# A change to a kernel

A Trainium2 kernel in Tile for eight cores. Each change is traced through the code before it is run; then its result is given, and at the end why.

## The inputs

From the reference program:

~~~python
D_MODEL = 1024
BATCH = 1
SEQ = 256
DEPTH = 2
GRID_W = 64
CTX_LEN = 256
HEAD_DIM = 64
ROPE_FREQS = HEAD_DIM // 4
ROPE_THETA = 10000.0
Q_BLOCK = 128
EPS = 1e-6
ATTN_SCALE = HEAD_DIM ** -0.5
FOURIER_GROUP_DIM = 64
FOURIER_GROUPS = (3 * D_MODEL // 8) // FOURIER_GROUP_DIM
FOURIER_WIDTH = FOURIER_GROUPS * FOURIER_GROUP_DIM
DIFF_HEADS = D_MODEL // 256
DIFF_QK_WIDTH = DIFF_HEADS * 2 * HEAD_DIM
DIFF_V_DIM = 2 * HEAD_DIM
DIFF_V_WIDTH = DIFF_HEADS * DIFF_V_DIM
GQA_Q_HEADS = D_MODEL // 128
GQA_GROUP = 4
GQA_KV_HEADS = GQA_Q_HEADS // GQA_GROUP
GQA_Q_WIDTH = GQA_Q_HEADS * HEAD_DIM
GQA_KV_WIDTH = GQA_KV_HEADS * HEAD_DIM
CONV_WIDTH = 3 * D_MODEL // 8
CONV_KERNEL = 31
N_BRANCHES = 4
D_FF = 4 * D_MODEL
N_MOD = 6
KV_SIZES = (DIFF_QK_WIDTH, DIFF_V_WIDTH, GQA_KV_WIDTH, GQA_KV_WIDTH)
REST_SIZES = (FOURIER_WIDTH, DIFF_QK_WIDTH, GQA_Q_WIDTH, 2 * CONV_WIDTH, N_BRANCHES * D_MODEL)
KV_COLS = sum(KV_SIZES)
IN_COLS = KV_COLS + sum(REST_SIZES)
~~~

The reference program's inputs, by name, type and shape, before any split over the cores:

~~~text
x: bfloat16 [1, 256, 1024]
c: bfloat16 [1, 1024]
ctx: bfloat16 [1, 256, 1024]
c_ctx: bfloat16 [1024]
w_mod: bfloat16 [2, 1024, 6144]
b_mod: bfloat16 [2, 6144]
g_pre_mix: bfloat16 [2, 1024]
g_post_mix: bfloat16 [2, 1024]
g_pre_mlp: bfloat16 [2, 1024]
g_post_mlp: bfloat16 [2, 1024]
w_in: bfloat16 [2, 1024, 7552]
q_norm: bfloat16 [2, 64]
k_norm: bfloat16 [2, 64]
diff_lambda: bfloat16 [2, 4, 64]
diff_subln: bfloat16 [2, 128]
conv_dw: bfloat16 [2, 31, 384]
conv_dw_bias: bfloat16 [2, 384]
conv_ln_g: bfloat16 [2, 384]
conv_ln_b: bfloat16 [2, 384]
w_br_fourier: bfloat16 [2, 384, 1024]
w_br_diff: bfloat16 [2, 512, 1024]
w_br_gqa: bfloat16 [2, 512, 1024]
w_br_conv: bfloat16 [2, 384, 1024]
w_out: bfloat16 [2, 1024, 1024]
w_ff1: bfloat16 [2, 1024, 4096]
w_ff2: bfloat16 [2, 4096, 1024]
~~~

## The kernel

This version passes the check below. Parts that the changes do not touch are left out, as marked.

~~~python
import contextlib
import math
import numpy as np
import ml_dtypes
from concourse import mybir
import concourse.bass as bass
BF = mybir.dt.bfloat16
H = mybir.dt.float16
F32 = mybir.dt.float32
A = mybir.ActivationFunctionType
ALU = mybir.AluOpType
AX = mybir.AxisListType
G8 = [list(range(8))]
# ... lines 14 to 61 left out
def kernel(tc, ins, outs):
# ... lines 63 to 70 left out
    def dep(frm, to, sync=False):
        tc.add_manual_dep(
            frm.ins, to.ins.name,
            mybir.DependencyInfo(mybir.DependencyClass.Sync if sync else mybir.DependencyClass.NoSync, mybir.DependencyReason.DATA),
            reason="order",
        )
    with tc.tile_pool(name="w", bufs=1) as wp, tc.tile_pool(name="act", bufs=1) as ap_, \
            tc.tile_pool(name="tmp", bufs=2) as tp, tc.tile_pool(name="sm", bufs=4) as sp, \
            tc.tile_pool(name="psA", bufs=4, space=bass.MemoryType.PSUM) as psA, \
            tc.tile_pool(name="psB", bufs=2, space=bass.MemoryType.PSUM) as psB, \
            tc.tile_pool(name="psC", bufs=2, space=bass.MemoryType.PSUM) as psC, contextlib.ExitStack() as ctx_:
        last_mm = {}
        ctx_.enter_context(tc.manual_schedule(engines={mybir.EngineType.PE}))
        def group(key, ps, pairs):
            n = len(pairs)
            first = last = None
            for i, (l, r) in enumerate(pairs):
                last = nc.tensor.matmul(ps, l, r, start=(i == 0), stop=(i == n - 1))
                if first is None:
                    first = last
            if key is not None:
                if key in last_mm:
                    dep(first, last_mm[key])
                last_mm[key] = last
            return last
        uid = [0]
        def U(s):
            uid[0] += 1
            return f"{s}_{uid[0]}"
        def bankA(dt=F32, n=512):
            return psA.tile([128, n], dt, name=U("psA"), tag="A")
        def bankB(dt=F32, n=512):
            return psB.tile([128, n], dt, name=U("psB"), tag="B")
        def bankC(dt=F32, n=512):
            return psC.tile([128, n], dt, name=U("psC"), tag="C")
        eps_t = ap_.tile([128, 1], F32, name="eps_t")
        nc.vector.memset(eps_t[:], EPS)
        epsf = ap_.tile([128, 1], F32, name="epsf")
        nc.vector.memset(epsf[:], EPS / 256)
        one_t = ap_.tile([128, 1], F32, name="one_t")
        nc.vector.memset(one_t[:], 1.0)
        st1 = ap_.tile([128, 128], BF, name="st1")
        st2 = ap_.tile([128, 128], BF, name="st2")
        st3 = ap_.tile([128, 128], BF, name="st3")
# ... lines 115 to 117 left out
        cc_raw = ap_.tile([128, 2], BF, name="cc_raw")
        nc.sync.dma_start(out=cc_raw[:, 0:1], in_=ins["c"][0].rearrange("(p o) -> p o", o=1))
        nc.sync.dma_start(out=cc_raw[:, 1:2], in_=ins["c_ctx"][:].rearrange("(p o) -> p o", o=1))
        wm = [None, None]
        def load_wm(l, eng, split):
            t = wp.tile([128, 6144], BF, name=f"wm{l}", tag="wm")
            wm[l] = t
            r = []
            for a, b in split:
                r.append(eng.dma_start(out=t[:, a:b], in_=ins["w_mod"][l][:, a:b]))
            return r
        wmt = wp.tile([128, 6144], BF, name="wm0", tag="wm")
        wm[0] = wmt
        nc.sync.dma_start(out=wmt[:, 0:2048], in_=ins["w_mod"][0][:, 0:2048])
        xin = {}
        xin_all = wp.tile([128, 4, 1024], BF, name="xin_all", tag="w2")
        for s in ("x", "ctx"):
            for i in range(2):
                t = xin_all[:, len(xin), :]
                nc.sync.dma_start(out=t, in_=ins[s][0, i * 128:(i + 1) * 128, :])
                xin[s, i] = t
        identb = ap_.tile([128, 128], BF, name="identb")
        nc.scalar.dma_start(out=identb[:], in_=idb_d[:, :])
        nc.scalar.dma_start(out=st1[0:96, :], in_=ins["b_mod"].rearrange("l (c p) -> (l c) p", p=128))
        nc.scalar.dma_start(out=st1[96:112, :], in_=ins["g_pre_mix"].rearrange("l (c p) -> (l c) p", p=128))
        cb = ap_.tile([128, 4, 128], H, name="cb")
        nc.scalar.dma_start(out=cb[:], in_=cb_d[:, :].rearrange("p (a b) -> p a b", a=4))
        ident, rotP, blk, ones = [cb[:, i, :] for i in range(4)]
        for l in range(2):
            nc.gpsimd.dma_start(out=st3[64 + 32 * l:64 + 32 * l + 31, 0:48], in_=ins["conv_dw"][l])
            nc.gpsimd.dma_start(out=st3[64 + 32 * l:64 + 32 * l + 30, 64:112], in_=ins["conv_dw"][l, 1:31, :])
        nc.gpsimd.dma_start(out=st2[48:50, 0:64], in_=ins["q_norm"][:, :])
        nc.gpsimd.dma_start(out=st2[48:50, 64:128], in_=ins["k_norm"][:, :])
# ... lines 151 to 154 left out
        own = ap_.tile([64, 1024], BF, name="own")
        lvt = ap_.tile([128, 2, 4, 64], BF, name="lvt")
        def late_params():
            def ld(out, in_):
                dep(nc.gpsimd.dma_start(out=out, in_=in_), gate[0])
            ld(st2[52:54, 0:48], ins["conv_dw_bias"][:, :])
            ld(st2[54:56, 0:48], ins["conv_ln_g"][:, :])
            ld(st2[56:58, 0:48], ins["conv_ln_b"][:, :])
            ld(st2[50:52, :], ins["diff_subln"][:, :])
            ld(st2[0:16, :], ins["g_post_mix"].rearrange("l (c p) -> (l c) p", p=128))
            ld(st2[16:32, :], ins["g_pre_mlp"].rearrange("l (c p) -> (l c) p", p=128))
            ld(st2[32:48, :], ins["g_post_mlp"].rearrange("l (c p) -> (l c) p", p=128))
            ld(lvt[:].rearrange("p l a d -> p (l a d)"), ins["diff_lambda"].rearrange("l a d -> (l a d)").partition_broadcast(128))
            ld(own[0:32, :], ins["x"][0, bass.ds(pid * 32, 32), :])
            ld(own[32:64, :], ins["ctx"][0, bass.ds(pid * 32, 32), :])
        W = {}
        chain = []
# ... lines 172 to 184 stand in the diff
            def ld(name, offs, width, total):
                t = wp.tile([128, 8, total], BF, name=f"{name}{l}", tag=name)
                W[name, l] = t
                for dst, o in offs:
                    eng.dma_start(out=t[:, :, dst:dst + width], in_=wi[:, bass.ds(o, width)].rearrange("(k p) f -> p k f", p=128))
                return t
            t3 = wp.tile([128, 8, 112], BF, name=f"wc{l}", tag="wc")
            W["wc", l] = t3
            nc.gpsimd.memset(t3[:, :, 48:64], 0.0)
            eng.dma_start(out=t3[:, :, 0:48], in_=wi[:, bass.ds(2688 + pid * 48, 48)].rearrange("(k p) f -> p k f", p=128))
            eng.dma_start(out=t3[:, :, 64:112], in_=wi[:, bass.ds(3072 + pid * 48, 48)].rearrange("(k p) f -> p k f", p=128))
# ... lines 196 to 198 left out
            t = wp.tile([128, 8, 256], BF, name=f"wtok{l}", tag="wtok")
            W["wtok", l] = t
# ... lines 201 to 203 left out
            t2 = wp.tile([128, 8, 128], BF, name=f"wg{l}", tag="wg")
            W["wg", l] = t2
# ... lines 206 to 208 left out
        def load_wgt(l, eng):
            wi = ins["w_in"][l]
            t4 = wp.tile([128, 8, 4, 128], BF, name=f"wgt{l}", tag="wgt")
            W["wgt", l] = t4
            for b in range(4):
                eng.dma_start(out=t4[:, :, b, :], in_=wi[:, bass.ds(3456 + b * 1024 + pid * 128, 128)].rearrange("(k p) f -> p k f", p=128))
        def load_br(l, eng):
            t = wp.tile([128, 4, 128], BF, name=f"wbd{l}", tag="wbd")
            W["wbd", l] = t
            eng.dma_start(out=t[:], in_=ins["w_br_diff"][l].rearrange("(k p) f -> p k f", p=128))
            t = wp.tile([128, 8, 128], BF, name=f"wbgf{l}", tag="wbgf")
            W["wbgf", l] = t
            eng.dma_start(out=t[0:64, :, :], in_=ins["w_br_gqa"][l].rearrange("(k p) f -> p k f", p=64))
            eng.dma_start(out=t[64:128, 0:6, :], in_=ins["w_br_fourier"][l].rearrange("(k p) f -> p k f", p=64))
            t = wp.tile([48, 8, 128], BF, name=f"wbc{l}", tag="wbc")
            W["wbc", l] = t
            eng.dma_start(out=t[:], in_=ins["w_br_conv"][l].rearrange("(k p) f -> p k f", p=48))
            t = wp.tile([128, 1024], BF, name=f"wo{l}", tag="wo")
            W["wo", l] = t
            eng.dma_start(out=t[:], in_=ins["w_out"][l])
        def load_ff(l, eng):
            t = wp.tile([128, 8, 512], BF, name=f"w1{l}", tag="w1")
            W["w1", l] = t
            eng.dma_start(out=t[:], in_=ins["w_ff1"][l].rearrange("(k p) f -> p k f", p=128))
            t = wp.tile([128, 4, 1024], BF, name=f"w2{l}", tag="w2")
            W["w2", l] = t
            eng.dma_start(out=t[:], in_=ins["w_ff2"][l].rearrange("(k p) f -> p k f", p=128))
        def gather(src, dst, pattern, stream, xns=3500):
            with tc.collective(replica_groups=G8, shared_outs=[dst], sems=1, stream=stream) as cc:
                (recv,) = cc.sems
# ... lines 239 to 249 stand in the diff
        nc.vector.tensor_scalar(cm[:], cc_raw[:], -40.0, None, op0=ALU.max)
        nc.scalar.activation(ce[:], cm[:], A.Exp, scale=-1.0)
        nc.vector.tensor_scalar(ce[:], ce[:], 1.0, None, op0=ALU.add)
        nc.vector.reciprocal(ce[:], ce[:])
        nc.vector.tensor_tensor(csil[:], ce[:], cc_raw[:], op=ALU.mult)
        mods = [ap_.tile([128, 48, 2], F32, name=f"mods{l}") for l in range(2)]
        def mod_part(l, c0, c1, stream):
            n = c1 - c0
            ps = bankC()
            for c in range(c0, c1):
                nc.tensor.matmul(ps[:, 2 * (c - c0):2 * (c - c0) + 2], wm[l][:, c * 128:(c + 1) * 128], csil[:], start=True, stop=True)
            src = ap_.tile([128, 2 * n], F32, name=U("msrc"))
            nc.vector.tensor_copy(src[:], ps[:, 0:2 * n])
            dst = ap_.tile([128, 8, 2 * n], F32, name=U("mdst"))
            trig = gather(src[:], dst[:], "R p f -> S p R f", stream, 5000)
            def fin():
                red = ap_.tile([128, 2 * n], F32, name=U("mred"))
                nc.vector.reduce_sum(red[:], dst[:].rearrange("p r f -> p f r"), axis=AX.X)
                nc.vector.tensor_tensor(mods[l][:, c0:c1, :], red[:].rearrange("p (c s) -> p c s", s=2), bmod[l][:, c0:c1].unsqueeze(2).to_broadcast([128, n, 2]), op=ALU.add)
            return trig, fin
        SH1, G1, GX1, SH2, G2, GX2 = {}, {}, {}, {}, {}, {}
        SI = {"x": 0, "ctx": 1}
        def mod_first(l):
            for s in ("x", "ctx"):
                si = SI[s]
                SH1[l, s] = mods[l][:, 0:8, si]
                t = ap_.tile([128, 8], F32, name=f"G1{l}{s}")
                nc.vector.scalar_tensor_tensor(t[:], mods[l][:, 8:16, si], 1.0, gpm[l], op0=ALU.add, op1=ALU.mult)
                G1[l, s] = t[:]
        def mod_rest(l, streams=("x", "ctx")):
            for s in streams:
                si = SI[s]
                t = ap_.tile([128, 8], F32, name=f"GX1{l}{s}")
                nc.vector.tensor_tensor(t[:], mods[l][:, 16:24, si], gpo[l], op=ALU.mult)
                GX1[l, s] = t[:]
                SH2[l, s] = mods[l][:, 24:32, si]
                t = ap_.tile([128, 8], F32, name=f"G2{l}{s}")
                nc.vector.scalar_tensor_tensor(t[:], mods[l][:, 32:40, si], 1.0, gpl[l], op0=ALU.add, op1=ALU.mult)
                G2[l, s] = t[:]
                t = ap_.tile([128, 8], F32, name=f"GX2{l}{s}")
                nc.vector.tensor_tensor(t[:], mods[l][:, 40:48, si], gpol[l], op=ALU.mult)
                GX2[l, s] = t[:]
# ... lines 292 to 294 left out
        def to_cols(st, pv):
            ps = bankC(BF, 128)
            nc.tensor.transpose(ps[:], st[:], identb[:])
            nc.vector.tensor_copy(pv[:], ps[:])
        bmod = [pv1[:, 48 * l:48 * l + 48] for l in range(2)]
        gpm = [pv1[:, 96 + 8 * l:104 + 8 * l] for l in range(2)]
        mod_trig, mod_fin = mod_part(0, 0, 16, "m")
        gate.append(mod_trig)
        late_params()
        to_cols(st1, pv1)
# ... lines 305 to 320 stand in the diff
                nc.scalar.activation(junk[:], xin[s, i], A.Square, accum_out=ssq[:, j:j + 1])
            jj = slice(2 * si, 2 * si + 2)
            nc.scalar.activation(rst[:, jj], ssq[:, jj], A.Ln, scale=1.0 / 1024, bias=eps_t[:])
            nc.scalar.activation(rst[:, jj], rst[:, jj], A.Exp, scale=-0.5)
            rhi = tp.tile([128, 2], H, name=U("rhi"), tag="rhi")
# ... lines 326 to 344 stand in the diff
                o = t[:, c, :]
                i_ = xnT[s][:, c, :]
                if c % 2 == 0:
# ... lines 348 to 353 stand in the diff
        ENG.dma_start(out=cs256[:], in_=cs256_d[:, :].rearrange("(k p) f -> p k f", p=128))
        ENG.dma_start(out=cs64[:], in_=cs64_d[:, :])
        xres = {}
        lam_init = [0.8 - 0.6 * math.exp(-0.3 * l) for l in range(2)]
        gpo = [pv2[:, 8 * l:8 * l + 8] for l in range(2)]
        gpl = [pv2[:, 16 + 8 * l:24 + 8 * l] for l in range(2)]
        gpol = [pv2[:, 32 + 8 * l:40 + 8 * l] for l in range(2)]
        qkn = [pv2[:, 48 + l:49 + l] for l in range(2)]
        dwb = [pv2[0:48, 52 + l:53 + l] for l in range(2)]
        lng = [pv2[0:48, 54 + l:55 + l] for l in range(2)]
# ... lines 364 to 368 left out
        def conv_weights(l):
            if l == 0:
                to_cols(st3, pv3)
            t = cdg[l]
            base = 64 + 32 * l
            for p0 in (0, 64):
                nc.vector.tensor_tensor(t[p0:p0 + 48, :, :], ident[p0:p0 + 48, p0:p0 + 48].unsqueeze(1).to_broadcast([48, 16, 48]),
                                        pv3[p0:p0 + 48, base:base + 32].rearrange("p (i two) -> p i two", two=2)[:, :, 0].unsqueeze(2).to_broadcast([48, 16, 48]), op=ALU.mult)
        def more_params():
            to_cols(st2, pv2)
            for l in range(2):
                t = ap_.tile([128, 1], F32, name=f"subl{l}")
                nc.vector.tensor_scalar(t[:], pv2[:, 50 + l:51 + l], 1.0 - lam_init[l], None, op0=ALU.mult)
                subl.append(t)
                t = ap_.tile([48, 1], F32, name=f"dwb16{l}")
                nc.vector.tensor_scalar(t[:], dwb[l], 1.0 / 16, None, op0=ALU.mult)
                dwb16.append(t[:])
        def lambdas():
# ... lines 387 to 392 left out
            nc.scalar.activation(le[:], ls[:], A.Exp)
            for l in range(2):
                t = ap_.tile([128, 1], F32, name=f"nlam{l}")
                nc.vector.tensor_tensor(t[:], le[:, 2 * l + 1:2 * l + 2], le[:, 2 * l:2 * l + 1], op=ALU.subtract)
                nc.vector.tensor_scalar(t[:], t[:], -lam_init[l], None, op0=ALU.add)
                nlam.append(t)
        def residual():
            pso = bankC(BF, 512)
            for c in range(8):
                nc.tensor.transpose(pso[:, c * 64:(c + 1) * 64], own[:, c * 128:(c + 1) * 128], identb[0:64, 0:64])
            pov = pso[:].rearrange("p (c s t) -> p c s t", c=8, s=2)
            for si, s in enumerate(("x", "ctx")):
                t = ap_.tile([128, 8, 32], F32, name=f"xres0{s}")
                nc.vector.tensor_copy(t[:], pov[:, :, si, :])
                xres[s] = t
        def sigmoid_from(out, in_, shape, scale=1.0, tagp="sg"):
            m = tp.tile(shape, F32, name=U("sgm"), tag=tagp + "m", bufs=2 if tagp == "gt" else 1)
            nc.vector.tensor_scalar(m[:], in_, -40.0, None, op0=ALU.max)
            nc.scalar.activation(m[:], m[:], A.Exp, scale=-1.0)
            nc.scalar.activation(m[:], m[:], A.Ln, bias=one_t[0:shape[0], :])
            nc.scalar.activation(out, m[:], A.Exp, scale=-1.0)
        KV = {}
        def rhs(l, s, c):
            return hT[l, s][:, c, :]
        def kv_tiles(l):
            dk = ap_.tile([128, 512], H, name=f"dk{l}", tag="dk", bufs=2)
            gk = ap_.tile([64, 512], H, name=f"gk{l}", tag="gk", bufs=2)
            v = ap_.tile([128, 4, 192], H, name=f"v{l}", tag="v", bufs=2)
# ... lines 421 to 427 stand in the diff
            group(None, ps[:, 0:256], [(W["wdk", l][:, c, :], rhs(l, s, c)) for c in range(8)])
            if s == "ctx":
                nc.scalar.activation(dk[:, 256:512], ps[:, 0:256], A.Copy)
                return
            kb = tp.tile([128, 256], H, name=U("kb"), tag="kb")
            nc.scalar.activation(kb[:], ps[:, 0:256], A.Copy)
            T_["dk", l] = (ps, kb)
        def p_dk2(l):
            ps, kb = T_["dk", l]
            dk = KV[l][0]
            ps2 = bankC()
            nc.tensor.matmul(ps2[:, 0:256], rotP, kb[:], start=True, stop=True)
            t1 = tp.tile([128, 256], F32, name=U("t1"), tag="t1")
            nc.vector.tensor_tensor(t1[:], ps[:, 0:256], rope[:, 0, :], op=ALU.mult)
            t2 = tp.tile([128, 256], F32, name=U("t2"), tag="t2")
            nc.vector.tensor_tensor(t2[:], ps2[:, 0:256], rope[:, 1, :], op=ALU.mult)
            nc.vector.tensor_tensor(dk[:, 0:256], t1[:], t2[:], op=ALU.add)
        def p_tok(l, s, kvonly=False):
# ... lines 446 to 448 left out
            ps = bankA()
            pv = ps[:].rearrange("p (i f) -> p i f", i=2)
            key = U("tok")
            for i in range(2):
                group(key, pv[:, i, 0:nw], [(hT[l, s][:, c, i * 128:(i + 1) * 128], W["wtok", l][:, c, 0:nw]) for c in range(8)])
# ... lines 454 to 458 left out
        def p_wg(l, s):
            ps = bankA()
            qk = ps[:, 0:256]
            group(None, qk, [(W["wg", l][:, c, :], rhs(l, s, c)) for c in range(8)])
            sq = tp.tile([128, 256], H, name=U("gsq"), tag="gsq")
            nc.scalar.activation(sq[:], qk, A.Square, scale=1.0 / 16)
            a = None
            if s == "x":
                a = tp.tile([128, 256], H, name=U("ga"), tag="ga")
                nc.scalar.activation(a[:], qk, A.Identity, scale=qkn[l], bias=0.0)
            T_["wg", l, s] = (ps, sq, a)
        def p_wg2(l, s, kvonly=False):
            ps, sq, a = T_["wg", l, s]
# ... lines 472 to 474 left out
            nc.tensor.matmul(ps3[:, 0:256], blk, sq[:], start=True, stop=True)
            r = tp.tile([128, 256], F32, name=U("gr"), tag="gr")
            nc.scalar.activation(r[:], ps3[:, 0:256], A.Ln, scale=256.0 / 64, bias=eps_t[:])
            nc.scalar.activation(r[:], r[:], A.Exp, scale=-0.5)
# ... lines 479 to 481 left out
            if s == "ctx":
# ... lines 483 to 485 left out
            else:
# ... lines 487 to 492 left out
                nc.vector.tensor_tensor(t1[:], t1[:], t2[:], op=ALU.add)
# ... lines 494 to 496 left out
        def p_dq(l, s):
            hq = tp.tile([128, 8, 128], H, name=U("hq"), tag="hq", bufs=1)
            nc.vector.tensor_copy(hq[:], hT[l, s][:, :, bass.ds(half * 128, 128)])
            ps = bankA()
            group(None, ps[:, 0:128], [(W["wdq", l][:, c, :], hq[:, c, :]) for c in range(8)])
            if s == "ctx":
                dq = tp.tile([128, 128], H, name=U("dq"), tag="dq")
                nc.scalar.activation(dq[:], ps[:, 0:128], A.Copy)
                T_["dq", l, s] = dq
            else:
                qb = tp.tile([128, 128], H, name=U("qb"), tag="qb")
                nc.scalar.activation(qb[:], ps[:, 0:128], A.Copy)
                T_["dqp", l] = (ps, qb)
        def p_dq2(l):
            ps, qb = T_["dqp", l]
            dq = tp.tile([128, 128], H, name=U("dq"), tag="dq")
            ps2 = bankC()
            nc.tensor.matmul(ps2[:, 0:128], rotP, qb[:], start=True, stop=True)
            t1 = tp.tile([128, 128], F32, name=U("q1"), tag="t1")
            nc.vector.tensor_tensor(t1[:], ps[:, 0:128], ropeh[:, 0, :], op=ALU.mult)
            t2 = tp.tile([128, 128], F32, name=U("q2"), tag="t2")
            nc.vector.tensor_tensor(t2[:], ps2[:, 0:128], ropeh[:, 1, :], op=ALU.mult)
            nc.vector.tensor_tensor(dq[:], t1[:], t2[:], op=ALU.add)
            T_["dq", l, "x"] = dq
        YC = {}
        def c_glu(l, s):
            ps = bankA()
            g = ps[0:112, 0:256]
            group(None, g, [(W["wc", l][:, c, :], rhs(l, s, c)) for c in range(8)])
            sg = tp.tile([48, 256], F32, name=U("cvs"), tag="cvs", bufs=1)
            sigmoid_from(sg[:], ps[64:112, 0:256], [48, 256], tagp="cv")
            vv = tp.tile([112, 288], H, name=U("vv"), tag="vv")
            nc.gpsimd.memset(vv[:], 0.0)
            nc.vector.tensor_tensor(vv[0:48, 15:271], ps[0:48, 0:256], sg[:], op=ALU.mult)
            nc.vector.tensor_tensor(vv[64:112, 14:270], ps[0:48, 0:256], sg[:], op=ALU.mult)
            T_["vv", l, s] = vv
        def c_taps(l, s):
            vv = T_["vv", l, s]
            pc = bankA()
            y = pc[0:48, 0:256]
            group(None, y, [(cdg[l][:, i, :], vv[:, 2 * i:2 * i + 256]) for i in range(16)])
            yb = tp.tile([48, 256], H, name=U("yb"), tag="yb")
            nc.scalar.activation(yb[:], y, A.Identity, bias=dwb[l])
            ysq = tp.tile([48, 256], H, name=U("ysq"), tag="ysq")
            nc.scalar.activation(ysq[:], y, A.Square, scale=1.0 / 16, bias=dwb16[l])
            T_["yb", l, s] = (yb, ysq)
        def c_stat(l, s):
            yb, ysq = T_["yb", l, s]
            pst = bankC()
            for i in range(2):
                nc.tensor.matmul(pst[:, 2 * i:2 * i + 1], yb[:, i * 128:(i + 1) * 128], ones[0:48, 0:1], start=True, stop=True)
                nc.tensor.matmul(pst[:, 2 * i + 1:2 * i + 2], ysq[:, i * 128:(i + 1) * 128], ones[0:48, 0:1], start=True, stop=True)
            st = tp.tile([128, 4], F32, name=U("cst"), tag="cst")
            nc.vector.tensor_copy(st[:], pst[:, 0:4])
            std = tp.tile([128, 8, 4], F32, name=U("cstd"), tag="cstd")
            gather(st[:], std[:], "R p f -> S p R f", "c" + s, 6000)
            T_["std", l, s] = std
        def c_ln(l, s):
# ... lines 555 to 572 left out
        def c_out(l, s):
            abf, abl = T_["abf", l, s]
            yb = T_["yb", l, s][0]
            pb = bankC()
            key = U("cb")
# ... lines 578 to 589 left out
            dst = tp.tile([48, 8, 256], H, name=U("ycd"), tag="ycd")
# ... lines 591 to 598 left out
        def f_a(l, s):
            u = U_F[l, s]
            ps = bankA()
            group(None, ps[0:64, :], [(u[:, i, :], cs256[:, i, :]) for i in range(2)])
            a = tp.tile([64, 512], H, name=U("fa"), tag="fa")
            nc.scalar.activation(a[:], ps[0:64, :], A.Copy)
            T_["fa", l, s] = a
        def f_b(l, s):
            a = T_["fa", l, s]
            y1 = y1_tile(l, s)
            ps2 = bankC()
            group(None, ps2[64:128, 0:256], [(cs64[:, 64 * i:64 * i + 64], a[:, 256 * i:256 * i + 256]) for i in range(2)])
            nc.scalar.activation(y1[64:128, 128:384], ps2[64:128, 0:256], A.Copy)
# ... lines 612 to 656 left out
        def a_gt(l, s):
            nk = keys_of(s)[1]
            nt = nk // 128
            pT = tp.tile([128, 4, 256], H, name=U("pT"), tag="pT", bufs=1)
            for i in range(2):
                p = T_["pT", l, s][i]
                pt = bankC(H, 512)
                for t in range(nt):
                    nc.tensor.transpose(pt[:, t * 128:(t + 1) * 128], p[:, t * 128:(t + 1) * 128], ident)
# ... lines 666 to 669 left out
                else:
                    nc.scalar.activation(o, i_, A.Copy)
            T_["gT", l, s] = pT
        def a_dv(l, s):
# ... lines 674 to 676 left out
            po = bankB()
            o = po[:, 0:128]
            group(None, o, [(v[:, t0 + t, 0:128], aT[:, t * 128:(t + 1) * 128]) for t in range(nk // 128)])
            osq = tp.tile([128, 128], BF, name=U("osq"), tag="osq")
            nc.scalar.activation(osq[:], o, A.Square)
            T_["do", l, s] = (o, osq)
        def a_gv(l, s):
# ... lines 684 to 687 left out
            po = bankB()
            group(None, po[0:64, 0:256], [(v[:, t0 + t, 128:192], pT[:, t, :]) for t in range(nk // 128)])
            nc.scalar.activation(y1[0:64, 128:384], po[0:64, 0:256], A.Copy)
        def a_dn(l, s):
# ... lines 692 to 696 left out
            nc.scalar.activation(rr[:], pn[:, 0:128], A.Ln, scale=1.0 / 128, bias=eps_t[:])
            nc.scalar.activation(rr[:], rr[:], A.Exp, scale=-0.5)
            nc.vector.scalar_tensor_tensor(y1[:, 0:128], o, subl[l][:], rr[:], op0=ALU.mult, op1=ALU.mult)
            dst = tp.tile([128, 8, 384], H, name=U("y1d"), tag="y1d")
            gather(y1[:], dst[:], "R p f -> S p R f", s, 6000)
            YS[l, s] = dst
        SG = {}
        def gates(l, s, h):
            if h == 0:
                SG[l, s] = tp.tile([128, 4, 256], H, name=U("sgt"), tag="sgt")
            sg = SG[l, s]
            b0 = 2 * h
            ps = bankA()
            key = U("gt")
            for b in range(2):
                group(key, ps[:, b * 256:(b + 1) * 256], [(W["wgt", l][:, c, b0 + b, :], rhs(l, s, c)) for c in range(8)])
            sigmoid_from(sg[:, b0:b0 + 2, :].rearrange("p b t -> p (b t)"), ps[:], [128, 512], tagp="gt")
        def m_att(l, s):
            d = YS[l, s]
            z1 = bankA()
            z2 = bankA()
            k1, k2 = U("z"), U("z")
            gf = W["wbgf", l]
# ... lines 720 to 724 left out
            group(k1, z1[:, 256:512], [(W["wbd", l][:, h, :], d[:, 2 * h:2 * h + 2, 0:128]) for h in range(4)])
            m1 = tp.tile([128, 512], H, name=U("m1"), tag="m1")
            nc.vector.tensor_tensor(m1[:], z1[:], SG[l, s][:, 0:2, :].rearrange("p b t -> p (b t)"), op=ALU.mult)
            T_["m", l, s] = (z2, k2, m1)
        def m_conv(l, s):
            z2, k2, m1 = T_["m", l, s]
            yc = YC[l, s]
            group(k2, z2[:, 256:512], [(W["wbc", l][:, r, :], yc[:, r, :]) for r in range(8)])
            m2 = tp.tile([128, 512], H, name=U("m2"), tag="m2", bufs=1)
            nc.vector.tensor_tensor(m2[:], z2[:], SG[l, s][:, 2:4, :].rearrange("p b t -> p (b t)"), op=ALU.mult)
            nc.vector.tensor_tensor(m1[:], m1[:], m2[:], op=ALU.add)
# ... lines 736 to 823 stand in the diff
        p_dq(0, X)
        c_taps(0, X)
        p_wg2(0, X)
        c_glu(0, C)
        p_dq2(0)
        c_stat(0, X)
        p_dk(0, C)
        p_tok(0, C)
        p_wg(0, C)
        lambdas()
# ... lines 834 to 911 stand in the diff
        p_tok(1, C, True)
        p_wg(1, C)
        a_ds(1, X)
        p_wg2(1, C, True)
        gates(1, X, 1)
        a_gs(1, X)
        c_ln(1, X)
        c_out(1, X)
        a_dt(1, X)
        a_gt(1, X)
        a_dv(1, X)
        a_gv(1, X)
        a_dn(1, X)
# ... lines 925 to 941 stand in the diff
~~~

## The check

Each version is built for the chip and then run in the instruction-level simulator with its race detector on. The run must end, and the outputs must be finite and agree with the reference within bounds. A version can fail by a data race, a semaphore race, a deadlock, NaN or inf, wrong values, a read of memory that it has not written, or a refusal by the build. The simulator fills memory that was never written with NaN and refuses most reads of bytes that still belong to an earlier tile. Tile gives a tile its slot at its first write; tiles of one tag take their slots in the order in which the code first writes them, while other ready work may be reordered; a deadlock over slots is found when the kernel is built.

## Change 1, to the kernel above

~~~diff
--- before.py
+++ after.py
@@ -172,13 +172,16 @@
         class Eng:
             def dma_start(self, out, in_):
                 i = nc.sync.dma_start(out=out, in_=in_)
-                if len(chain) >= 2:
-                    dep(i, chain[-2], sync=True)
+                if len(chain) >= depth[0]:
+                    dep(i, chain[-depth[0]], sync=True)
                 elif gate:
                     dep(i, gate[0], sync=False)
+                if hold:
+                    dep(i, hold[0], sync=True)
+                    hold.clear()
                 chain.append(i)
                 return i
-        gate = []
+        gate, hold, depth = [], [], [4]
         ENG = Eng()
         def load_win(l, eng):
             wi = ins["w_in"][l]
@@ -239,11 +242,14 @@
                 inc = cc.remote_dma_broadcast_einops(dst, src, remote_sem=recv, repeat=pattern)
                 cc.wait_inc(recv, inc, acquire=[dst], expected_ns=xns)
                 return cc.last_trigger
-        def rscatter(src, dst, pattern, stream):
-            with tc.collective(replica_groups=G8, shared_outs=[dst], shared_ins=[src], sems=1, stream=stream) as cc:
+        def exchange(src, dst, stream):
+            with tc.collective(replica_groups=G8, shared_outs=[dst], sems=1, stream=stream) as cc:
                 (recv,) = cc.sems
-                inc = cc.remote_dma_broadcast_einops(dst, src, remote_sem=recv, reduce=pattern, op=ALU.add)
-                cc.wait_inc(recv, inc, acquire=[dst], acquire_for_writing=[src], expected_ns=3500)
+                inc = cc.remote_dma_broadcast_einops(dst, src, remote_sem=recv, rearrange="R p S f -> S p R f")
+                cc.wait_inc(recv, inc, acquire=[dst], expected_ns=3000)
+        T_ = {}
+        start_ = contextlib.ExitStack()
+        start_.enter_context(tc.manual_schedule(engines={mybir.EngineType.DVE, mybir.EngineType.Activation}))
         csil = ap_.tile([128, 2], H, name="csil")
         ce = ap_.tile([128, 2], F32, name="ce")
         cm = ap_.tile([128, 2], F32, name="cm")
@@ -305,16 +311,17 @@
         hT = {}
         ssq = ap_.tile([128, 4], F32, name="ssq")
         rst = ap_.tile([128, 4], F32, name="rst")
-        xnT = {}
-        for si, s in enumerate(("x", "ctx")):
-            pst = []
+        xnT, xps = {}, {}
+        def x_tr(s):
+            xps[s] = []
             for hf in range(2):
                 ps = bankA(BF, 1024)
-                pst.append(ps)
+                xps[s].append(ps)
                 for i in range(2):
                     for c in range(4):
                         nc.tensor.transpose(ps[:, c * 256 + i * 128:c * 256 + i * 128 + 128], xin[s, i][:, (4 * hf + c) * 128:(4 * hf + c + 1) * 128], identb[:])
-            hl = []
+        def x_rms(s):
+            si = SI[s]
             for i in range(2):
                 j = 2 * si + i
                 junk = wp.tile([128, 1024], H, name=U("junk"), tag="wo")
@@ -326,19 +333,19 @@
             nc.vector.tensor_copy(rhi[:], rst[:, jj])
             rlo = tp.tile([128, 2], H, name=U("rlo"), tag="rlo")
             nc.vector.tensor_tensor(rlo[:], rst[:, jj], rhi[:], op=ALU.subtract)
+            T_["rhl", s] = (rhi, rlo)
+        def x_norm(s):
             rb = bankC()
             key = U("rb")
             for i in range(2):
-                group(key, rb[:, i * 128:i * 128 + 128], [(h_[:, i:i + 1].to_broadcast([128, 128]), ident) for h_ in (rhi, rlo)])
+                group(key, rb[:, i * 128:i * 128 + 128], [(h_[:, i:i + 1].to_broadcast([128, 128]), ident) for h_ in T_["rhl", s]])
             rbs = tp.tile([128, 256], F32, name=U("rbs"), tag="rbs", bufs=1)
             nc.scalar.activation(rbs[:], rb[:, 0:256], A.Copy)
-            t = wp.tile([128, 8, 256], F32, name=f"xnT{s}", tag="w1" if s == "x" else "wgt")
+            t = wp.tile([128, 8, 256], F32, name=f"xnT{s}", tag="w1")
             xnT[s] = t
             for hf in range(2):
-                nc.vector.tensor_tensor(t[:, 4 * hf:4 * hf + 4, :], pst[hf][:].rearrange("p (c t) -> p c t", c=4), rbs[:].unsqueeze(1).to_broadcast([128, 4, 256]), op=ALU.mult)
-        mod_fin()
-        mod_first(0)
-        for s in ("x", "ctx"):
+                nc.vector.tensor_tensor(t[:, 4 * hf:4 * hf + 4, :], xps[s][hf][:].rearrange("p (c t) -> p c t", c=4), rbs[:].unsqueeze(1).to_broadcast([128, 4, 256]), op=ALU.mult)
+        def x_mod(s):
             t = ap_.tile([128, 8, 256], H, name=f"hT0{s}", tag=f"hT{s}")
             hT[0, s] = t
             for c in range(8):
@@ -348,6 +355,15 @@
                     nc.vector.tensor_scalar(o, i_, G1[0, s][:, c:c + 1], SH1[0, s][:, c:c + 1], op0=ALU.mult, op1=ALU.add)
                 else:
                     nc.scalar.activation(o, i_, A.Identity, scale=G1[0, s][:, c:c + 1], bias=SH1[0, s][:, c:c + 1])
+        x_tr("x")
+        x_rms("x")
+        x_norm("x")
+        mod_fin()
+        mod_first(0)
+        x_mod("x")
+        start_.close()
+        x_tr("ctx")
+        x_rms("ctx")
         load_win(0, ENG)
         load_wgt(0, ENG)
         nc.vector.tensor_copy(ropeh[:], rope[:, :, bass.ds(half * 128, 128)])
@@ -421,7 +437,6 @@
             KV[l] = (dk, gk, v)
         QS = {}
         U_F = {}
-        T_ = {}
         def p_dk(l, s):
             dk, gk, v = KV[l]
             ps = bankA()
@@ -736,88 +751,99 @@
             mg = tp.tile([128, 256], H, name=U("mg"), tag="mg")
             nc.vector.tensor_tensor(mg[:], m1[:, 0:256], m1[:, 256:512], op=ALU.add)
             T_["mg", l, s] = mg
-        def m_out(l, s):
-            mg = T_["mg", l, s]
-            src = tp.tile([128, 8, 256], H, name=U("osrc"), tag="rsrc")
-            for c0 in range(0, 8, 2):
+        def send(s, hf, groups):
+            src = tp.tile([128, 8, 128], H, name=U("osrc"), tag="rsrc", bufs=4)
+            for k in range(2):
                 ps = bankA()
                 key = U("o")
                 for c in range(2):
-                    group(key, ps[:, c * 256:(c + 1) * 256], [(W["wo", l][:, (c0 + c) * 128:(c0 + c + 1) * 128], mg[:])])
-                out = src[:, c0:c0 + 2, :].rearrange("p c t -> p (c t)")
-                if c0 % 4 == 0:
-                    nc.scalar.activation(out, ps[:], A.Copy)
+                    group(key, ps[:, c * 256:(c + 1) * 256], groups(4 * hf + 2 * k + c))
+                out = src[:, :, 64 * k:64 * k + 64].rearrange("p s (c t) -> p c s t", c=2)
+                in_ = ps[:].rearrange("p (c s t) -> p c s t", c=2, s=8)
+                if k == 0:
+                    nc.scalar.activation(out, in_, A.Copy)
                 else:
-                    nc.vector.tensor_copy(out, ps[:])
-            z = tp.tile([128, 8, 32], H, name=U("oz"), tag="rz")
-            rscatter(src[:], z[:], "R p c (S t) -> S p c t", s)
-            T_["z", s] = z
+                    nc.vector.tensor_copy(out, in_)
+            z = tp.tile([128, 8, 128], H, name=U("oz"), tag="rz", bufs=4)
+            exchange(src[:], z[:], s)
+            T_["z", s, hf] = z
+        def m_out(l, s):
+            mg = T_["mg", l, s]
+            for hf in range(2):
+                send(s, hf, lambda c: [(W["wo", l][:, c * 128:(c + 1) * 128], mg[:])])
         def bc(v):
             return v.unsqueeze(2).to_broadcast([128, 8, 32])
-        def rms_bcast(src, tag, eps=None):
-            sq = tp.tile([128, 8, 32], BF, name=U("nsq"), tag=tag + "sq")
-            nc.scalar.activation(sq[:], src, A.Square)
+        def ssum(sq):
             ps = bankC()
             group(None, ps[:, 0:32], [(ones, sq[:, c, :]) for c in range(8)])
-            r = tp.tile([128, 32], F32, name=U("nr"), tag=tag + "r")
-            nc.scalar.activation(r[:], ps[:, 0:32], A.Ln, scale=1.0 / 1024, bias=(eps or eps_t)[:])
+            return ps
+        def rstd(ps, eps):
+            r = tp.tile([128, 32], F32, name=U("nr"), tag="nr")
+            nc.scalar.activation(r[:], ps[:, 0:32], A.Ln, scale=1.0 / 1024, bias=eps[:])
             nc.scalar.activation(r[:], r[:], A.Exp, scale=-0.5)
             return r[:].unsqueeze(1).to_broadcast([128, 8, 32])
-        def add_branch(s, z, gx, eps=None):
-            r = rms_bcast(z[:], "pa", eps)
+        def x_sum(s, gx):
+            ps = bankB()
+            key = U("xs")
+            for hf in range(2):
+                z = T_["z", s, hf]
+                group(key, ps[:, 128 * hf:128 * hf + 128], [(ident, z[:, r, :]) for r in range(8)])
+            zz = ps[:, 0:256].rearrange("p (c t) -> p c t", c=8)
+            sq = tp.tile([128, 8, 32], BF, name=U("nsq"), tag="nsq")
+            nc.scalar.activation(sq[:], zz, A.Square)
             t = tp.tile([128, 8, 32], F32, name=U("nt"), tag="nt")
-            nc.vector.tensor_tensor(t[:], z[:], bc(gx), op=ALU.mult)
+            nc.vector.tensor_tensor(t[:], zz, bc(gx), op=ALU.mult)
+            T_["xs", s] = (sq, t)
+        def x_add(s, eps, last=False):
+            sq, t = T_["xs", s]
+            r = rstd(ssum(sq), eps)
             nc.vector.tensor_tensor(t[:], t[:], r, op=ALU.mult)
-            xn = tp.tile([128, 8, 32], F32, name=U("xn"), tag="xn" + s)
+            if last:
+                xn = tp.tile([128, 8, 32], BF, name=U("xb"), tag="xb")
+            else:
+                xn = tp.tile([128, 8, 32], F32, name=U("xn"), tag="xn" + s)
             nc.vector.tensor_tensor(xn[:], t[:], xres[s][:], op=ALU.add)
             xres[s] = xn
-        def renorm(s, g, sh, name):
+            if not last:
+                sq = tp.tile([128, 8, 32], BF, name=U("nsq"), tag="nsq")
+                nc.scalar.activation(sq[:], xn[:], A.Square)
+                T_["xs2", s] = sq
+        def x_nrm(s, g, sh, name):
             x = xres[s]
-            r = rms_bcast(x[:], "pb")
             t = tp.tile([128, 8, 32], F32, name=U("ht"), tag="nt")
             nc.vector.tensor_tensor(t[:], x[:], bc(g), op=ALU.mult)
+            r = rstd(ssum(T_["xs2", s]), eps_t)
             nc.vector.tensor_tensor(t[:], t[:], r, op=ALU.mult)
             h = tp.tile([128, 8, 32], H, name=U("hsrc"), tag="hsrc")
             nc.vector.tensor_tensor(h[:], t[:], bc(sh), op=ALU.add)
-            dst = ap_.tile([128, 8, 256], H, name=U(name), tag=name + s)
+            dst = ap_.tile([128, 8, 256], H, name=U(name), tag="hT" + s)
             gather(h[:], dst[:].rearrange("p c (r t) -> p c r t", t=32), "R p c t -> S p c R t", s)
             return dst
-        def m_ff1(l, s, h):
-            f = tp.tile([128, 4, 256], H, name=U("ff"), tag="ff")
-            for q0 in range(0, 4, 2):
-                ps = bankA()
-                key = U("f1")
-                for q in range(2):
-                    group(key, ps[:, q * 256:(q + 1) * 256], [(W["w1", l][:, c, (q0 + q) * 128:(q0 + q + 1) * 128], h[:, c, :]) for c in range(8)])
-                rl = tp.tile([128, 512], H, name=U("rl"), tag="rl")
-                nc.scalar.activation(rl[:], ps[:], A.Relu, scale=0.25)
-                nc.vector.tensor_tensor(f[:, q0:q0 + 2, :].rearrange("p q t -> p (q t)"), rl[:], rl[:], op=ALU.mult)
-            T_["ff", s] = f
-        def m_ff2(l, s):
+        def m_ff1(l, s, hf):
+            h = hT["m", l, s]
+            if hf == 0:
+                T_["ff", s] = tp.tile([128, 4, 256], H, name=U("ff"), tag="ff")
             f = T_["ff", s]
-            src = tp.tile([128, 8, 256], H, name=U("fsrc"), tag="rsrc")
-            for c0 in range(0, 8, 2):
-                ps = bankA()
-                key = U("f2")
-                for c in range(2):
-                    group(key, ps[:, c * 256:(c + 1) * 256], [(W["w2", l][:, q, (c0 + c) * 128:(c0 + c + 1) * 128], f[:, q, :]) for q in range(4)])
-                out = src[:, c0:c0 + 2, :].rearrange("p c t -> p (c t)")
-                if c0 % 4 == 0:
-                    nc.scalar.activation(out, ps[:], A.Copy)
-                else:
-                    nc.vector.tensor_copy(out, ps[:])
-            z = tp.tile([128, 8, 32], H, name=U("fz"), tag="rz")
-            rscatter(src[:], z[:], "R p c (S t) -> S p c t", s)
-            T_["z", s] = z
-        def post_mix(l, s):
-            add_branch(s, T_["z", s], GX1[l, s])
-            hT["m", l, s] = renorm(s, G2[l, s], SH2[l, s], "hm")
+            q0 = 2 * hf
+            ps = bankA()
+            key = U("f1")
+            for q in range(2):
+                group(key, ps[:, q * 256:(q + 1) * 256], [(W["w1", l][:, c, (q0 + q) * 128:(q0 + q + 1) * 128], h[:, c, :]) for c in range(8)])
+            rl = tp.tile([128, 512], H, name=U("rl"), tag="rl")
+            nc.scalar.activation(rl[:], ps[:], A.Relu, scale=0.25)
+            nc.vector.tensor_tensor(f[:, q0:q0 + 2, :].rearrange("p q t -> p (q t)"), rl[:], rl[:], op=ALU.mult)
+            return ps
+        def m_ff2(l, s, hf):
+            f = T_["ff", s]
+            send(s, hf, lambda c: [(W["w2", l][:, q, c * 128:(c + 1) * 128], f[:, q, :]) for q in range(4)])
         X, C = "x", "ctx"
         kv_tiles(0)
         c_glu(0, X)
         conv_weights(0)
         p_dk(0, X)
+        x_norm(C)
         p_tok(0, X)
+        x_mod(C)
         p_dk2(0)
         more_params()
         p_wg(0, X)
@@ -834,78 +860,90 @@
         c_taps(0, C)
         p_wg2(0, C)
         f_a(0, X)
+        c_stat(0, C)
         a_ds(0, X)
-        c_stat(0, C)
+        f_b(0, X)
         a_gs(0, X)
-        f_b(0, X)
         gates(0, X, 0)
+        p_dq(0, C)
         a_dt(0, X)
-        p_dq(0, C)
+        c_ln(0, X)
+        c_out(0, X)
         a_gt(0, X)
         a_dv(0, X)
-        c_ln(0, X)
-        c_out(0, X)
+        gates(0, X, 1)
         a_gv(0, X)
         a_dn(0, X)
-        gates(0, X, 1)
+        depth[0] = 2
+        load_br(0, ENG)
+        ENG.dma_start(out=wmt[:, 2048:6144], in_=ins["w_mod"][0][:, 2048:6144])
+        load_ff(0, ENG)
+        load_win(1, ENG)
         a_ds(0, C)
         a_gs(0, C)
         f_a(0, C)
-        load_br(0, ENG)
-        ENG.dma_start(out=wmt[:, 2048:6144], in_=ins["w_mod"][0][:, 2048:6144])
-        load_ff(0, ENG)
-        residual()
+        c_ln(0, C)
+        c_out(0, C)
+        gates(0, C, 0)
         f_b(0, C)
         a_dt(0, C)
         a_gt(0, C)
-        gates(0, C, 0)
+        residual()
         a_dv(0, C)
         a_gv(0, C)
-        c_ln(0, C)
-        c_out(0, C)
         a_dn(0, C)
         m_att(0, X)
         m_conv(0, X)
+        _, fin = mod_part(0, 16, 48, "m")
+        m_out(0, X)
         gates(0, C, 1)
-        m_out(0, X)
-        _, fin = mod_part(0, 16, 48, "m")
-        m_att(0, C)
-        m_conv(0, C)
-        load_win(1, ENG)
-        load_wgt(1, ENG)
         fin()
         mod_rest(0)
+        m_att(0, C)
+        x_sum(X, GX1[0, X])
+        m_conv(0, C)
+        x_add(X, eps_t)
         m_out(0, C)
-        load_wm(1, ENG, [(0, 6144)])
+        x_nrm_ = x_nrm
+        hT["m", 0, X] = x_nrm(X, G2[0, X], SH2[0, X], "hm")
+        conv_weights(1)
+        x_sum(C, GX1[0, C])
+        x_add(C, eps_t)
+        first = m_ff1(0, X, 0)
+        hT["m", 0, C] = x_nrm(C, G2[0, C], SH2[0, C], "hm")
+        m_ff1(0, X, 1)
+        m_ff2(0, X, 0)
+        m_ff2(0, X, 1)
+        load_wm(1, ENG, [(0, 3072), (3072, 6144)])
+        load_wgt(1, ENG)
         load_br(1, ENG)
-        post_mix(0, X)
-        conv_weights(1)
+        m_ff1(0, C, 0)
+        m_ff1(0, C, 1)
+        x_sum(X, GX2[0, X])
         _, fin = mod_part(1, 0, 48, "m")
-        m_ff1(0, X, hT["m", 0, X])
-        post_mix(0, C)
-        m_ff2(0, X)
-        m_ff1(0, C, hT["m", 0, C])
-        m_ff2(0, C)
+        m_ff2(0, C, 0)
+        x_add(X, epsf)
+        m_ff2(0, C, 1)
         fin()
         mod_first(1)
         mod_rest(1, (X,))
         load_ff(1, ENG)
-        for s in (X, C):
-            add_branch(s, T_["z", s], GX2[0, s], epsf)
-            hT[1, s] = renorm(s, G1[1, s], SH1[1, s], "hT")
-            if s == X:
-                kv_tiles(1)
-                c_glu(1, X)
-                p_dk(1, X)
-                p_tok(1, X)
-                p_dk2(1)
-                p_wg(1, X)
-                c_taps(1, X)
-                p_dq(1, X)
-                p_wg2(1, X)
-                c_stat(1, X)
-                p_dq2(1)
-                f_a(1, X)
+        hT[1, X] = x_nrm(X, G1[1, X], SH1[1, X], "hT")
+        kv_tiles(1)
+        x_sum(C, GX2[0, C])
+        x_add(C, epsf)
+        c_glu(1, X)
+        hT[1, C] = x_nrm(C, G1[1, C], SH1[1, C], "hT")
+        p_dk(1, X)
+        p_tok(1, X)
+        p_dk2(1)
+        p_wg(1, X)
+        c_taps(1, X)
+        p_dq(1, X)
+        p_wg2(1, X)
+        c_stat(1, X)
+        p_dq2(1)
+        f_a(1, X)
         gates(1, X, 0)
         f_b(1, X)
         p_dk(1, C)
@@ -925,17 +963,22 @@
         m_att(1, X)
         m_conv(1, X)
         m_out(1, X)
-        post_mix(1, X)
-        m_ff1(1, X, hT["m", 1, X])
-        m_ff2(1, X)
-        add_branch(X, T_["z", X], GX2[1, X], epsf)
-        xb = tp.tile([128, 8, 32], BF, name="xb")
-        nc.vector.tensor_copy(xb[:], xres["x"][:])
+        x_sum(X, GX1[1, X])
+        x_add(X, eps_t)
+        hT["m", 1, X] = x_nrm(X, G2[1, X], SH2[1, X], "hm")
+        m_ff1(1, X, 0)
+        m_ff1(1, X, 1)
+        m_ff2(1, X, 0)
+        m_ff2(1, X, 1)
+        x_sum(X, GX2[1, X])
+        x_add(X, epsf, last=True)
+        xb = xres[X]
         ps = bankC(BF, 1024)
         for c in range(8):
             nc.tensor.transpose(ps[0:32, c * 128:(c + 1) * 128], xb[:, c, :], identb[:])
         ob = tp.tile([32, 1024], BF, name="ob", bufs=1)
-        nc.vector.tensor_copy(ob[:], ps[0:32, :])
+        nc.vector.tensor_copy(ob[:, 0:512], ps[0:32, 0:512])
+        nc.scalar.activation(ob[:, 512:1024], ps[0:32, 512:1024], A.Copy)
         od = wp.tile([32, 8, 1024], BF, name="od", tag="wm")
         gather(ob[:], od[:], "R p f -> S p R f", "x")
         nc.sync.dma_start(out=outs[0][0].rearrange("(r t) d -> t r d", t=32), in_=od[:])
~~~

### Trace

1. The diff, in order.
 - `Eng`: DMA chain depth becomes `depth[0]` (4, later 2); a `hold` list is added.
 - `rscatter` (remote reduce) becomes `exchange` (remote rearrange, no `shared_ins`). `T_` moves up; a manual DVE and Activation schedule opens.
 - The input norm splits into `x_tr`, `x_rms`, `x_norm`, `x_mod`; both `xnT` tiles use tag `w1`; the ctx half is deferred.
 - `send` uses `rsrc` and `rz` at 4 bufs, halves of 128 columns; `x_sum` sums on the PE in a bankB tile.
 - `x_add`, `x_nrm` share tags `nsq`, `nr`, `nt`; the normed gather lands in tag `hT`+s.
 - The layer order and load order change; the final output copy is split between DVE and ACT.

2. Names. `depth`, `hold` and `gate` are locals of `kernel`, bound before the first `dma_start` through `ENG`. Trips of the chain: DMAs 1 to 4 see `len(chain)` 0..3 and take `elif gate`; `mod_trig` is appended before `load_win(0, ENG)`. The fifth waits on `chain[-4]`, the first. After `depth[0] = 2` each waits on the second before it. `hold` is never filled, so that branch is dead. All edges point backwards.

3. Is `T_` bound before use? `T_["rhl", s] = (rhi, rlo)` is the first write, and `T_ = {}` now precedes it; the later `T_ = {}`, which would have erased it, is removed.

4. Manual start region. DVE order as written: csil steps, the `mod_part` copy, `to_cols(st1)`, rhi/rlo, the `x_norm` products, the `mod_fin` reduce, `mod_first`, `x_mod`. PE order: mod matmuls, st1 transpose, x transposes, rb. Every operand comes from an instruction written earlier, so the operands alone form no cycle among the three in-order queues. `start_` opens inside `ctx_` and closes first.

5. Can bankA (4 slots) starve? `x_tr("x")` takes 2, freed by `x_norm("x")`. `x_tr("ctx")` takes 2 and holds them to `x_norm(C)`. Meanwhile `c_glu(0, X)` takes one and `p_dk(0, X)` one: four in all, none waiting. `x_norm(C)` needs only bankC, then frees two before `p_tok(0, X)`. `p_dk2` then frees its own. No cycle arises.

6. Tag `w1`, one slot of 8 KiB: `xnT` x is 8·256·4 = 8192 bytes, and ctx is equal. The ctx write in `x_norm(C)` follows `x_mod("x")`, the last reader of x. `load_ff(0)` follows `x_mod(C)`. `load_wgt(0)` no longer shares with ctx. `c_glu(0, C)` reads `hT[0, C]` after `x_mod(C)` writes it.

7. Layout of `send`. For hf=0, k=0: PSUM columns are (c 2, s 8, t 32), and `src[:, :, 0:64]` viewed `p c s t` receives them, so f = 32c+t for destination s. k=1 gives f = 64+32c+t; hf=1 carries channel blocks 4 to 7. `"R p S f -> S p R f"` gives core S each sender's [p, f] at `z[:, R, :]`. `x_sum` adds r = 0..7 through `ident` into columns 128hf..128hf+127. Column 128·1+64+32+31 = 255 is block 7, token 31, so `(c t)` with c=8 is right. `ident` and `z` are both fp16; the output is 128 fp32 columns within one bank.

8. Does the second group's `start` damage the first sum? Group hf=0 has finished when hf=1 begins on disjoint columns. The Trainium skill (PSUM) states that `first_mm` clears bits of the bank, not data, and nothing accumulates into the first half again. `key` orders them, and the PE is in program order anyway.

9. Could removing `acquire_for_writing=[src]` leave `src` rewritten too early? The old reduce exposed `src` as `shared_ins`; the new form is a push with the same call and wait as `gather`, whose `h` source in tag `hsrc` is likewise reused. The local read belongs to the tracked remote DMA, and `rsrc` has 4 slots. The destination remains in `shared_outs` and `acquire`. Two exchanges run back to back on one stream, each inside its own `tc.collective(... sems=1 ...)`. The Trainium skill does not say how these semaphores are managed; no printed line shows sharing.

10. `rz` slots: attention X0, X1, C0, C1 fill four. `m_ff2(0, X, 0)` takes X0's, read by `x_sum(X, GX1...)` earlier; `m_ff2(0, C, ...)` takes C's after `x_sum(C, GX1...)`. Layer 1 takes X's two after `x_sum(X, GX2...)`, then C's two after `x_sum(C, GX2...)`. In order throughout.

11. Tag `hT`, one slot per stream. `hT["m", 0, X]` needs `hT[0, X]` finished: the last printed reader `gates(0, X, 1)` precedes. For ctx, `gates(0, C, 1)` precedes `x_nrm(C, ...)`. `hT[1, X]` follows both `m_ff1(0, X, ...)`; `hT[1, C]` follows both `m_ff1(0, C, ...)`. `hT["m", 1, X]` follows `gates(1, X, 1)`.

12. `nsq` (2 bufs): x_sum X sq1, x_add X sq2, x_nrm X reads sq2, x_sum C sq3 in sq1's slot, x_add C sq4 in sq2's slot. The ffn round repeats this order. `nt` alternates similarly: t1 dies in `x_add(X)` before `x_sum(C)` needs it. `nr` tiles are consumed within their function.

13. Weights, one slot each. `load_win(1)` now comes before `a_ds(0, C)`: the layer-0 projections, `p_dq(0, C)` last, are already issued. `load_wgt(1)` follows `gates(0, C, 1)`; `load_br(1)` follows `m_out(0, C)`; `load_wm(1)` follows `mod_part(0, 16, 48)`; `load_ff(1)` follows `m_ff2(0, C, 1)`. The SP queue therefore waits only on earlier work.

14. Parameters: `GX1[0, X]` is looked up after `mod_rest(0)`; `GX2[0, C]` is also set there; `G1[1, C]` comes from `mod_first(1)`, after `fin()`. `residual()` precedes `x_add(X)`. `m_att(0, C)` holds z2 in bankA while `x_sum` uses bankB, so the pools do not collide.

15. Space: `rz` grows from 1 to 8 KiB, `rsrc` stays 8 KiB, two `hm` tiles (8 KiB) vanish, and `nsq`/`nr` shrink. The net falls.

16. Last lines: `ob` is read from one bf16 PSUM bank by DVE and ACT. Would they collide? Both touch the same `ps` tile, and Tile serializes two engines within one bank of a tensor. Both write SBUF, so the PSUM write-dtype rule does not arise. `xb` is produced directly in bf16 by `x_add`, one rounding as before.

17. Left out: `a_ds`, `a_gs`, `a_dt`, `c_ln` bodies; the change does not touch them. The riskiest access is the push into `z`, closed by `cc.wait_inc(recv, inc, acquire=[dst], ...)` with the ready handling of `shared_outs`. No fault was found; a pass is forecast, with residual doubt on back-to-back exchanges in one stream.

Verdict before the run: it passes the check (chance of passing: 80 in 100).

### Result

The version passed the check.

## Why change 1 passed

A near version deadlocked:

~~~text
concourse.bass_interp.DeadlockException: Deadlock detected!
Tile wc1_834 (needed by I-835, InstMemset from kernel.py::196) is waiting for a slot of tag 'wc' of pool 'w' (bufs=1); all of that tag's slots are held by wc0_303.
Tile xnTctx_376 (needed by I-377, InstTensorTensor from kernel.py::347) is waiting for a slot of tag 'wgt' of pool 'w' (bufs=1); all of that tag's slots are held by wgt0_319.
If the tiles on a line above must be live at the same time, raise bufs= for their tag or give some of them another tag.
Core 0, ins I-400, InstTensorScalarPtr from kernel.py::355 deadlocked waiting for instruction I-377, InstTensorTensor from kernel.py::347 to complete in instruction I-400
[cut]
~~~

From that version to this one:

~~~diff
--- before.py
+++ after.py
@@ -342,5 +342,5 @@
             rbs = tp.tile([128, 256], F32, name=U("rbs"), tag="rbs", bufs=1)
             nc.scalar.activation(rbs[:], rb[:, 0:256], A.Copy)
-            t = wp.tile([128, 8, 256], F32, name=f"xnT{s}", tag="w1" if s == "x" else "wgt")
+            t = wp.tile([128, 8, 256], F32, name=f"xnT{s}", tag="w1")
             xnT[s] = t
             for hf in range(2):
~~~

The place most easily broken is the scratch tile of the ctx norm. The change moves `x_norm(C)` behind `load_win(0, ENG)` and `load_wgt(0, ENG)`. The kernel before it wrote both `xnT` tiles ahead of those loads, so there ctx could borrow `wgt`.

In the near version `wgt0` takes the only `wgt` slot first. It is released after its last reader, `gates(0, C, 1)`. That group reads `hT[0, C]`, which `x_mod(C)` makes from `xnT` ctx, and that tile waits for `wgt0` to leave: a cycle. The message prints it: `xnTctx_376` waits while the slot is "held by wgt0_319", and I-400 (likely `x_mod(C)`'s first `tensor_scalar`) waits for I-377. The `wc1_834` line is likely a consequence: `c_glu(0, C)`, which also needs `hT[0, C]`, still has to read `wc0_303`.

The line that prevents this is `tag="w1"`. There the first writes run `xnT` x, `xnT` ctx, then the layer-0 `w1` weights. The x tile's last reader is `x_mod("x")`, before `x_norm(C)`; the ctx tile's is `x_mod(C)`, before `load_ff(0, ENG)`. Every release lies earlier. The rule is the settled one on first-write order and slots, with the message showing its breach. The build found the near version's deadlock, so no program reached a chip.

The trace in hindsight. The forecast was right. Step 6 decided it: "`load_wgt(0)` no longer shares with ctx", with the `w1` order x, ctx, `load_ff(0)`. It did not spell out the cycle that sharing would have made, and step 17 named the push into `z` as the riskiest access instead.



The pass settles, for the simulator, step 9's doubt about two exchanges on one stream and the reuse of `src`; step 9's "The local read belongs to the tracked remote DMA" and step 17's "ready handling" were guesses. Steps 11 and 17 leaned on left-out bodies such as `a_ds` and `c_ln`. On a chip: not run.

To carry over. When a tile's first write moves later past a load that shares its one-slot tag, check that the earlier holder's last reader does not depend on the moved tile.
